# A change to a kernel

A Trainium2 kernel in raw Bass. Each change is traced through the code before it is run; then its result is given, and at the end why.

## The inputs

From the reference program:

~~~python
D_MODEL = 2048
BATCH = 1
SEQ = 256
DEPTH = 2
GRID_W = 64
CTX_LEN = 256
GLA_HEADS = 4
GLA_DK = 128
GLA_DV = 256
GATE_RANK = 16
GATE_NORM = 16.0
CHUNK = 64
FN_GROUPS = 4
FN_GROUP_W = 256
MIX_W = GLA_HEADS * GLA_DV + FN_GROUPS * FN_GROUP_W
Q_OFF = 0
K_OFF = Q_OFF + GLA_HEADS * GLA_DK
V_OFF = K_OFF + GLA_HEADS * GLA_DK
R_OFF = V_OFF + GLA_HEADS * GLA_DV
ZF_OFF = R_OFF + GLA_HEADS * GLA_DV
ZB_OFF = ZF_OFF + GATE_RANK
F_OFF = ZB_OFF + GATE_RANK
IN_W = F_OFF + FN_GROUPS * FN_GROUP_W
D_CONV = D_MODEL
CONV_W = 31
D_FF = -(-8 * D_MODEL // (3 * 256)) * 256
EPS = 1e-6
kernel_name = 'hybrid_gla_fnet_conformer_dit_block'
_drawn_inputs = setup_inputs
def setup_inputs(seed: int = 0) -> dict:
    key = jax.random.key(seed)
    ks = iter(jax.random.split(key, 40))
    nrm = lambda shape, scale: jax.random.normal(next(ks), shape, jnp.float32) * scale
    D = D_MODEL
    ne = (DEPTH + 1) // 2
    no = DEPTH // 2
    return {
        'x': nrm((BATCH, SEQ, D), 1.0),
        'c': nrm((BATCH, D), 1.0),
        'ctx': nrm((BATCH, CTX_LEN, D), 1.0),
        'c_ctx': nrm((D,), 1.0),
        'ada_w': nrm((DEPTH, D, 6 * D), 0.5 * D ** -0.5),
        'ada_b': nrm((DEPTH, 6 * D), 0.01),
        'norm_mix_g': 1.0 + nrm((DEPTH, D), 0.05),
        'norm_ffn_g': 1.0 + nrm((DEPTH, D), 0.05),
        'ffn_w_in': nrm((DEPTH, D, 2 * D_FF), D ** -0.5),
        'ffn_w_out': nrm((DEPTH, D_FF, D), D_FF ** -0.5),
        'gm_w_in': nrm((ne, D, IN_W), D ** -0.5),
        'gla_gate_w_fwd': nrm((ne, GATE_RANK, GLA_HEADS * GLA_DK), GATE_RANK ** -0.5),
        'gla_gate_b_fwd': nrm((ne, GLA_HEADS * GLA_DK), 0.1),
        'gla_gate_w_bwd': nrm((ne, GATE_RANK, GLA_HEADS * GLA_DK), GATE_RANK ** -0.5),
        'gla_gate_b_bwd': nrm((ne, GLA_HEADS * GLA_DK), 0.1),
        'gla_norm_g': 1.0 + nrm((ne, GLA_DV), 0.05),
        'gm_w_out': nrm((ne, MIX_W, D), MIX_W ** -0.5),
        'cv_w_pw1': nrm((no, D, 2 * D_CONV), D ** -0.5),
        'cv_b_pw1': nrm((no, 2 * D_CONV), 0.01),
        'cv_w_dw': nrm((no, CONV_W, D_CONV), CONV_W ** -0.5),
        'cv_b_dw': nrm((no, D_CONV), 0.01),
        'cv_ln_g': 1.0 + nrm((no, D_CONV), 0.05),
        'cv_ln_b': nrm((no, D_CONV), 0.01),
        'cv_w_pw2': nrm((no, D_CONV, D), D_CONV ** -0.5),
        'cv_b_pw2': nrm((no, D), 0.01),
        'final_norm_g': 1.0 + nrm((D,), 0.05),
    }
def setup_inputs(seed=0):
    import zlib
    import numpy as np
    out = dict(_drawn_inputs(seed))
    spreads = {}
    factors = {'ctx': 3.382,
     'c_ctx': 5.523,
     'ada_b': 4.196,
     'norm_mix_g': 3.053,
     'norm_ffn_g': 3.162,
     'gla_gate_b_fwd': 8.0,
     'gla_gate_b_bwd': 7.218,
     'gla_norm_g': 8.0,
     'cv_b_pw1': 49.854,
     'cv_b_dw': 38.326,
     'cv_ln_g': 22.947,
     'cv_ln_b': 176.197,
     'cv_b_pw2': 64.0}
    for name, (base, spread) in spreads.items():
        noise = np.random.default_rng([zlib.crc32(name.encode()), seed]).standard_normal(out[name].shape)
        drawn = base * np.exp(spread * noise) if base else spread * noise
        out[name] = __import__('jax').numpy.asarray(drawn.astype(out[name].dtype))
    for name, factor in factors.items():
        out[name] = (out[name] * factor).astype(out[name].dtype)
    return out
~~~

## The kernel

This version passes the check below. Parts that the changes do not touch are left out, as marked.

~~~python
from contextlib import ExitStack
import concourse.bass as bass
from concourse import mybir
F32 = mybir.dt.float32
F32R = mybir.dt.float32r
U32 = mybir.dt.uint32
ALU = mybir.AluOpType
ACT = mybir.ActivationFunctionType
P = 128
D = 2048
KC = D // P
SEQ = 256
TT = SEQ // P
HEADS, DK, DV, CHUNK, RANK = 4, 128, 256, 64, 16
FN_W = 256
NW = 512
KS = 4
Q_OFF, K_OFF, V_OFF, R_OFF, Z_OFF, F_OFF = 0, 512, 1024, 2048, 3072, 3104
# ... lines 19 to 21 left out
CONV_W = 31
# ... lines 23 to 44 left out
    def at(self, more=0):
        return self.n + more if self.it is None else self.it * self.per + (self.n + more)
# ... lines 47 to 60 left out
def program(nc, x, c, ctx, c_ctx, ada_w, ada_b, norm_mix_g, norm_ffn_g, ffn_w_in, ffn_w_out, gm_w_in,
            gate_w_f, gate_b_f, gate_w_b, gate_b_b, gla_norm_g, gm_w_out, cv_w_pw1, cv_b_pw1, cv_w_dw,
            cv_b_dw, cv_ln_g, cv_ln_b, cv_w_pw2, cv_b_pw2, final_norm_g, pos_embed, matrices, dft, out):
    with ExitStack() as stack:
        def sb(name, shape, dt=F32, on=stack):
            return on.enter_context(nc.sbuf_tensor(name, shape, dt))
        def sem(name):
            return stack.enter_context(nc.semaphore(name))
        w_raw = sb("w_raw", [P, 4, KS * NW])
        w_hi = sb("w_hi", [P, 2, KS * NW], F32R)
        w_lo = sb("w_lo", [P, 2, KS * NW], F32R)
        ada_raw = sb("ada_raw", [P, 2, KS * NW])
        a_hi = sb("a_hi", [P, KC, SEQ], F32R)
        a_lo = sb("a_lo", [P, KC, SEQ], F32R)
        mats = sb("mats", [P, M_END])
        ones = sb("ones", [P, P])
        mod = sb("mod", [P, 2 * 6 * KC, 2])
        vecs = sb("vecs", [P, V_END])
        w_dw = sb("w_dw", [P, KC, 32])
        c_pad = sb("c_pad", [P, KC, 32])
        ada_rows = sb("ada_rows", [P, NW])
        ssq = sb("ssq", [P, 8])
        rstd = sb("rstd", [P, 8])
        gain = sb("gain", [P, KC])
        gain_ctx = sb("gain_ctx", [P, KC])
        gla_g = sb("gla_g", [P, DV])
        arena0 = sb("arena0", [P, 20 * 256])
        with ExitStack() as early:
            ac_hi = sb("ac_hi", [P, KC, SEQ], F32R, early)
            ac_lo = sb("ac_lo", [P, KC, SEQ], F32R, early)
        with ExitStack() as late:
            hid_hi = sb("hid_hi", [P, KS, SEQ], F32R, late)
            hid_lo = sb("hid_lo", [P, KS, SEQ], F32R, late)
        arena1 = sb("arena1", [P, 32 * 256])
        arena2 = sb("arena2", [P, 28 * 256])
        def part(arena, kib, *shape):
            n = 1
            for d in shape:
                n *= d
            flat = arena[:, int(kib * 256):int(kib * 256) + n]
            if len(shape) == 1:
                return flat
            names = "abcd"[:len(shape)]
            return flat.rearrange(f"p ({' '.join(names)}) -> p {' '.join(names)}",
                                  **{k: v for k, v in zip(names[1:], shape[1:])})
        x_in = part(arena0, 0, TT, D)
        ctx_in = part(arena2, 0, TT, D)
        pe_in = part(arena1, 0, TT, D)
        dw_stage = part(arena1, 16, D)
        vec_stage = part(arena1, 24, 3, P)
        a32_mix = part(arena2, 16, 2, 2, SEQ)
        k_tok = part(arena0, 0, TT, 512)
        v_tok = part(arena0, 4, TT, 1024)
        g_tok = part(arena0, 12, TT, 2, 512)
        kc_tok = part(arena2, 0, TT, 512)
        vc_tok = part(arena2, 4, TT, 1024)
# ... lines 117 to 123 stand in the diff
        k_tail = part(arena1, 16, TT, 2, 512)
        qT = part(arena1, 24, HEADS, SEQ)
        kT = part(arena1, 28, HEADS, SEQ)
        r_tok = part(arena2, 0, TT, 1024)
        f_tok = part(arena2, 8, TT, 1024)
        qd = part(arena2, 16, 2, SEQ)
        ki = part(arena2, 18, 2, SEQ)
        states = part(arena2, 20, 2, 3, DV)
        att = part(arena2, 26, 2, TT, P)
        dec = part(arena1, 15.5, 2, 4)
        dft_cs = part(arena0, 16, 2, 512)
        o_tmp = part(arena1, 12, TT, DV)
        o_dump = part(arena1, 14, DV)
        fn_cs = part(arena2, 0, 2, 2, 512)
        h = part(arena0, 0, TT, D)
        sg = part(arena0, 16, TT, NW)
        pe_out = part(arena1, 16, TT, D)
        gate_bc = part(arena1, 8, D)
        acc = part(arena1, 16, TT, D)
        conv_v = part(arena1, 16, KC, SEQ)
        uT = part(arena2, 0, KC, SEQ + 2 * HALO)
        sq = part(arena2, 0, KC, SEQ)
        b2_row = part(arena2, 0, D)
        fin_g = part(arena2, 0, D)
        b1_row = part(arena1, 8, 2, NW)
        hid_tok = part(arena2, 18, TT, NW)
        a32_ffn = part(arena2, 22, 2, 2, SEQ)
        prod = part(arena2, 22, 4, SEQ)
        pool_acc = part(arena2, 26, SEQ)
        pool_acc2 = part(arena2, 27, SEQ)
        mean_bc = part(arena2, 26, SEQ)
        rstd_bc = part(arena2, 27, SEQ)
        diag = part(arena2, 18, NW)
        A = [stack.enter_context(nc.psum_tensor(f"A{n}", [P, 512], F32)) for n in range(4)]
        O = [stack.enter_context(nc.psum_tensor(f"O{n}", [P, 512], F32)) for n in range(2)]
        T = stack.enter_context(nc.psum_tensor("T", [P, 512], F32))
        AD = stack.enter_context(nc.psum_tensor("AD", [P, 512], F32))
        w_landed = [sem(f"w_landed{n}") for n in range(4)]
        ada_landed = [sem(f"ada_landed{n}") for n in range(2)]
        pw1_ada_landed = [sem(f"pw1_ada_landed{n}") for n in range(2)]
        start_landed = [sem(f"start_landed{n}") for n in range(5)]
        NAMES = """hi_ready lo_ready w_used ada_used rows_copied a_full tile_done a_free o_full o_free t_full
            t_free small_landed mats_landed x_landed ctx_landed cleared c_ready dve_step act_step x_ready
            ssq_ready hn_ready a32_even hi_done gain_ready z_ready w2_cleared w2_landed log_ready g_ready
            exp_ready qk_ready qd_ready att_ready sig_ready osq_ready gated dft_landed recip_ready y_hi root_ready h_landed
            diag_ready sg_ready hid_hi_ready h_ready b1_landed u_ready piece_done prod_ready prod_added conv_dve
            xc_ready sq_ready yn_ready ln_hi ln_lo b2_landed fin_landed result_ready stored start_used
            ada_summed""".split()
        (hi_ready, lo_ready, w_used, ada_used, rows_copied, a_full, tile_done, a_free, o_full, o_free, t_full,
         t_free, small_landed, mats_landed, x_landed, ctx_landed, cleared, c_ready, dve_step, act_step, x_ready,
         ssq_ready, hn_ready, a32_even, hi_done, gain_ready, z_ready, w2_cleared, w2_landed, log_ready, g_ready,
# ... lines 175 to 182 left out
        def modc(layer, what, which=0):
# ... lines 184 to 234 left out
        def next_ada_slab(eng, U, src):
# ... lines 236 to 244 left out
            dst = ada_raw[:, n % 2, :].rearrange("p (k n) -> p k n", k=KS)
            eng.dma_start(dst, src).then_inc(ada_arrival(U)[0], 16)
# ... lines 247 to 249 left out
        def _(sp):
            S = Tally()
            def load(src):
# ... lines 253 to 256 left out
                dst = w_raw[:, S.n % 4, :].rearrange("p (k n) -> p k n", k=src.shape[1])
                sp.dma_start(dst, src).then_inc(w_landed[S.n % 4], 16)
# ... lines 259 to 357 left out
        def _(pool):
# ... lines 359 to 379 left out
            def add_products(first, last):
                for n in range(first, last):
                    start = 0 if n < CONV_W else CONV_W
                    dst = pool_acc if n < CONV_W else pool_acc2
# ... lines 384 to 386 left out
                    if n == start + 1:
                        nc.gpsimd.tensor_tensor(dst, prod[:, start % 4, :], prod[:, n % 4, :], ALU.add).then_inc(prod_added, 2)
                        C.n += 2
                    else:
                        pool.wait_ge(prod_added, C.at())
                        nc.gpsimd.tensor_tensor(dst, dst, prod[:, n % 4, :], ALU.add).then_inc(prod_added, 1)
# ... lines 393 to 400 left out
        def _(pe):
            S, A_, O_, T_ = Tally(), Tally(), Tally(), Tally()
            U = Tally()
            G, V = Tally(), Tally()
# ... lines 405 to 411 left out
            def take_o():
                if O_.n >= 2:
                    pe.wait_ge(o_free, O_.at(-1))
                O_.n += 1
                return O[(O_.n - 1) % 2]
# ... lines 417 to 431 left out
            def slab(banks, sources, k0, first, last, seeded=False, take=take_a):
                pe.wait_ge(lo_ready, S.at(1))
                for n, (hi, lo, tile) in enumerate(sources):
# ... lines 435 to 491 left out
            pe.wait_ge(mats_landed, 16)
            pe.wait_ge(small_landed, 16 * 13)
            bank = take_t()
            for slot, n in ((0, P), (1, P), (2, V_END - 2 * P)):
                mm = nc.tensor.transpose(bank[:, slot * P:slot * P + n], vec_stage[0:n, slot, :], ident[0:n, 0:n])
            mm.then_inc(t_full, 1)
            bank = take_t()
            for k in range(KC):
                mm = nc.tensor.transpose(bank[:, 32 * k:32 * k + 32], dw_stage[0:32, k * P:(k + 1) * P],
                                         ident[0:32, 0:32])
            mm.then_inc(t_full, 1)
            pe.wait_ge(c_ready, 1)
            for n in range(START_SLABS):
                q = n % 4
                if q == 0 and n > 0:
                    pe.wait_ge(rows_copied, n // 4)
                pe.wait_ge(start_landed[n % 5], 16 * (n // 5 + 1))
                for k in range(KS):
                    mm = nc.tensor.matmul(AD[32 * k:32 * k + 32, :], c_pad[:, KS * q + k, :],
                                          START_RING[n % 5][:, k * NW:(k + 1) * NW], start=q == 0,
                                          stop=q == 3, tile_position=(0, 32 * k))
                mm.then_inc(start_used, 1)
                if q == 3:
                    G.n += 1
                    pending[0] = "pe"
                    ada_turn()
                if n % 8 == 7:
                    pairs = (n // 8 * 2, n // 8 * 2 + 1)
                    norm_turn(x_in, hn_ready, 2, pairs)
                    norm_turn(ctx_in, hn_ready, 4, pairs)
            lat = [(a_hi, a_lo, t) for t in range(TT)]
            both = lat + [(ac_hi, ac_lo, t) for t in range(TT)]
            pe.wait_ge(lo_ready, S.at(1))
            pe.wait_ge(a_free, A_.at())
            for n, (hi, lo) in enumerate(((a_hi, a_lo), (ac_hi, ac_lo))):
                bank = take_a()
                for k in range(KC):
                    wh = w_hi[:, S.n % 2, k * P:(k + 1) * P]
                    wl = w_lo[:, S.n % 2, k * P:(k + 1) * P]
                    nc.tensor.matmul(bank[:, 0:SEQ], wh, hi[:, k, :], start=k == 0, stop=False)
                    nc.tensor.matmul(bank[:, 0:SEQ], wh, lo[:, k, :], start=False, stop=False)
                    mm = nc.tensor.matmul(bank[:, 0:SEQ], wl, hi[:, k, :], start=False, stop=k == KC - 1)
                mm.then_inc(tile_done if n == 0 else w_used, 1)
            S.n += 1
            def gate_pre(n):
                t, d = n // 2, n % 2
                bank = take_o()
# ... lines 539 to 545 stand in the diff
                        near = mat(M_BEFORE_ALL if d else M_AFTER_ALL)
                        far = t == d
                        mm = nc.tensor.matmul(bank[:, :], near, gc_tok[:, t, d, :], start=True, stop=not far)
                        if far:
                            mm = nc.tensor.matmul(bank[:, :], mat(M_ALL), gc_tok[:, 1 - t, d, :], start=False, stop=True)
                        mm.then_inc(o_full, 1)
            def ctx_states():
                pe.wait_ge(o_free, O_.at())
                for hd in range(HEADS):
                    bank = take_o()
                    for d in range(2):
                        for t in range(TT):
                            mm = nc.tensor.matmul(bank[:, d * DV:(d + 1) * DV], kc_tail[:, t, d, hd * DK:(hd + 1) * DK],
                                                  vc_tok[:, t, hd * DV:(hd + 1) * DV], start=t == 0, stop=t == 1)
                    mm.then_inc(o_full, 1)
            def lat_tails():
                for t in range(TT):
                    for d in range(2):
                        bank = take_o()
                        nc.tensor.matmul(bank[:, :], mat(M_BEFORE if d else M_AFTER), g_tok[:, t, d, :],
                                         start=True, stop=True).then_inc(o_full, 1)
            def turn_qk():
                for src in (q_tok, k_tok):
                    for t in range(TT):
                        bank = take_t()
                        for hd in range(HEADS):
                            mm = nc.tensor.transpose(bank[:, hd * P:(hd + 1) * P], src[:, t, hd * DK:(hd + 1) * DK], ident)
                        mm.then_inc(t_full, 1)
            def head_sums(hd):
                bank = take_t()
                for d in range(2):
                    for t in range(TT):
                        mm = nc.tensor.matmul(bank[:, d * SEQ + t * P:d * SEQ + (t + 1) * P],
                                              g_tok[:, t, d, hd * DK:(hd + 1) * DK], mat(M_INC_B if d else M_INC_F),
                                              start=True, stop=True)
                mm.then_inc(t_full, 1)
            def head_scores(hd):
                bank = take_t()
                for d in range(2):
                    for t in range(TT):
                        n = (d * TT + t) * P
                        mm = nc.tensor.matmul(bank[:, n:n + P], ki[:, d, t * P:(t + 1) * P], qd[:, d, t * P:(t + 1) * P],
                                              start=True, stop=True)
                mm.then_inc(t_full, 1)
            def head_update(hd, m):
                for d in range(2):
                    bank = take_o()
# ... lines 593 to 597 left out
            def head_out(hd):
                pe.wait_ge(t_free, T_.at())
                pe.wait_ge(o_free, O_.at())
# ... lines 601 to 615 left out
            for n, (what, _, shared) in enumerate(MIX):
# ... lines 617 to 655 left out
            def fnet(g):
# ... lines 657 to 662 left out
                pe.wait_ge(o_free, O_.at())
# ... lines 664 to 702 left out
            def ffn(layer, diags):
# ... lines 704 to 717 left out
                steps = [(S, 12), (A_, 4), (O_, 8)] + ([(T_, 3), (U, 4), (V, 16)] if layer == 0 else [(T_, 2)])
# ... lines 719 to 806 left out
        def _(act):
            S, W, D_, F, T_, O_ = Tally(), Tally(), Tally(), Tally(), Tally(), Tally()
# ... lines 809 to 820 left out
                if last:
                    act.wait_ge(w_used, W.at())
                else:
                    act.wait_ge(tile_done, D_.at(1))
                    D_.n += 1
            def chained(ins):
                step[0] += 1
                ins.then_inc(act_step, 1)
                act.wait_ge(act_step, step[0])
            def root(v):
                R.n += 1
                act.wait_ge(recip_ready, R.n)
                nc.scalar.activation(v, v, ACT.Sqrt).then_inc(root_ready, 1)
            R = Tally()
            def sums_of_squares(src, dump, sem_, values, slot):
                for t in range(TT):
                    act.wait_ge(sem_, values[t])
                    nc.scalar.activation(dump[:, t, :], src[:, t, :], ACT.Square,
                                         accum_out=ssq[:, slot + t:slot + t + 1]).then_inc(ssq_ready, 1)
                root(rstd[:, slot:slot + TT])
            N = Tally()
            FREE = Tally()
            def norm_out(hi, add, a32, g=gain, pairs=range(KC // 2)):
                for j in pairs:
                    k = 2 * j + 1
                    act.wait_ge(a_full, F.at(1))
                    F.n += 1
                    if FREE.n >= 2:
                        act.wait_ge(a_free, FREE.n - 1)
                    N.n += 1
                    act.wait_ge(a32_even, N.n)
                    chained(nc.scalar.activation(a32[:, j % 2, 1, :], A[FREE.n % 4][:, SEQ:2 * SEQ], ACT.Identity,
                                                 bias=add[:, k:k + 1], scale=g[:, k:k + 1]))
                    nc.scalar.activation(hi[:, 2 * j:2 * j + 2, :], a32[:, j % 2, :, :], ACT.Copy).then_inc(hi_done, 1)
                    FREE.n += 1
            act.wait_ge(cleared, 3)
            nc.scalar.activation(c_pad[:, :, 0:2], vecs[:, V_C:V_C + 2 * KC].rearrange("p (w k) -> p k w", w=2),
                                 ACT.Silu).then_inc(c_ready, 1)
            sums_of_squares(x_in, pe_in, x_ready, (1, 2), 0)
            act.wait_ge(ctx_landed, 16)
            sums_of_squares(ctx_in, pe_in, x_ready, (2, 2), 2)
            split()
            for m in range(4):
                pairs = (2 * m, 2 * m + 1)
                act.wait_ge(gain_ready, 2 * (m + 1))
                norm_out(a_hi, modc(0, SHIFT_MIX), a32_mix, gain, pairs)
# ... lines 867 to 879 stand in the diff
                    for d in range(2):
                        act.wait_ge(o_full, O_.at(1))
                        nc.scalar.activation(dst[:, t, d, :], O[O_.n % 2][:, :], ACT.Exp).then_inc(exp_ready, 1)
                        O_.n += 1
            def head_exps(hd):
                act.wait_ge(t_full, T_.at(1))
                T_.n += 1
                both_d = T[:, :].rearrange("p (d s) -> p d s", d=2)
                nc.scalar.activation(qd, both_d, ACT.Exp)
                nc.scalar.activation(ki, both_d, ACT.Exp, scale=-1.0).then_inc(exp_ready, 1)
            def y_out(k0):
                act.wait_ge(t_full, T_.at(1))
                nc.scalar.activation(a_hi[:, k0:k0 + 2, :], T[:, :].rearrange("p (k s) -> p k s", k=2),
                                     ACT.Copy).then_inc(y_hi, 1)
                T_.n += 1
            ad = Ada()
            T_.n = 2 + START_UNITS
            ad.slabs = 4 * START_UNITS
            for n, (what, n0, shared) in enumerate(MIX):
                for q in range(KC // KS):
# ... lines 900 to 907 stand in the diff
                            if what == "r":
                                tile_ends(t == tiles - 1)
                                nc.scalar.activation(r_tok[:, t, n0 - R_OFF:n0 - R_OFF + NW], A[(A_MIX[n] + t) % 4][:, :],
                                                     ACT.Sigmoid).then_inc(sig_ready, 1)
                            elif t < tiles - 1:
                                D_.n += 1
                    if n == 3 and q == 0:
                        tails(kc_tail)
                    if n == 3 and q == 1:
                        O_.n += HEADS
                    if n == 3 and q == 2:
                        tails(k_tail)
                    if n == 4 and q == 0:
                        T_.n += 4
                    if n >= 4:
                        if q == 0:
                            head_exps(n - 4)
                        if q == 1:
                            T_.n += 1
                            O_.n += 2
                        if q == 2:
                            O_.n += 4
                        if q == 3:
                            act.wait_ge(a_full, F.at(1))
                            F.n += 1
                            if n > 4:
                                act.wait_ge(a_free, A_MIX[n - 1] + 3)
                            for t in range(TT):
                                if t == 1:
                                    act.wait_ge(osq_ready, TT * (n - 4) + 1)
                                nc.scalar.activation(o_dump, A[(A_MIX[n] + 2) % 4][:, t * DV:(t + 1) * DV], ACT.Square,
                                                     accum_out=ssq[:, 4 + t:5 + t]).then_inc(osq_ready, 1)
                            root(rstd[:, 4:4 + TT])
                    ad.work(ADA_MIX[4 * n + q])
            for j in range(4):
                y_out(2 * j)
            for m in range(4):
                for q in range(KC // KS):
                    split()
                    T_.n += ad.turned() + (q == 0)
                    if m == 0 and q < 2:
                        for g in (2 * q, 2 * q + 1):
                            O_.n += 2
                            y_out(8 + 2 * g)
                    ad.work(1)
                D_.n += 1
            T_.n += ad.turned()
            def ffn(layer):
# ... lines 956 to 969 left out
                def hidden_hi():
                    for t, bank in enumerate((T, AD)):
# ... lines 972 to 994 left out
            def conv_products(piece, b_col, first, last):
                for n in range(first, last):
# ... lines 997 to 1003 left out
                    dst = prod[:, n % 4:n % 4 + 1, :]
                    src = uT[:, piece(m), tap:tap + SEQ]
                    if n == 0:
                        nc.scalar.activation(dst, src, ACT.Identity, scale=w, bias=b_col).then_inc(prod_ready, 1)
                    else:
                        nc.scalar.activation(dst, src, ACT.Copy, scale=w).then_inc(prod_ready, 1)
# ... lines 1010 to 1041 left out
            for j in range(KC // 2):
# ... lines 1043 to 1045 left out
                for e in range(2):
                    k = 2 * j + e
                    chained(nc.scalar.activation(a32_ffn[:, j % 2, e, :], conv_v[:, k, :], ACT.Silu,
                                                 bias=vecs[:, V_LNB + k:V_LNB + k + 1], scale=vecs[:, V_LNG + k:V_LNG + k + 1]))
# ... lines 1050 to 1061 left out
        def _(dve):
            S, W, D_, F, T_, O_, FREE, OW = Tally(), Tally(), Tally(), Tally(), Tally(), Tally(), Tally(), Tally()
            G, SIG, SG, H, X = Tally(), Tally(), Tally(), Tally(), Tally()
            step, norms, ssqs = [0], [0], [0]
            W.n = -1
            def split():
# ... lines 1068 to 1071 left out
                nc.vector.tensor_tensor(w_lo[:, S.n % 2, :], w_raw[:, S.n % 4, :], w_hi[:, S.n % 2, :].bitcast(F32),
                                        ALU.subtract).then_inc(lo_ready, 1)
# ... lines 1074 to 1080 left out
            def chained(ins):
                step[0] += 1
                ins.then_inc(dve_step, 1)
                dve.wait_ge(dve_step, step[0])
# ... lines 1085 to 1087 left out
            def o_whole():
                OW.n += 1
                dve.wait_ge(o_full, OW.at())
                O_.n += 1
                return O[(O_.n - 1) % 2]
# ... lines 1093 to 1096 left out
            def ada_add(offset=None):
                t_whole()
                dst = mod[:, (G.n - 1) * 4:G.n * 4, :] if offset is None else mod[:, bass.ds(offset, 4), :]
                if G.it is None and not summed_by_dve(G.n - 1) or G.it is not None and not summed_by_dve(G.n):
                    turned = T[:, 0:8].rearrange("p (k w) -> p k w", w=2)
                else:
                    dst, turned = dst[:, :, 0:1], T[:, 0:4].rearrange("p (k w) -> p k w", w=1)
                nc.vector.tensor_tensor(dst, dst, turned, ALU.add).then_inc(t_free, 1)
# ... lines 1105 to 1135 left out
            def inverse_rms(slot, n, width):
                chained(nc.vector.tensor_scalar(rstd[:, slot:slot + n], ssq[:, slot:slot + n], 1.0 / width, EPS, ALU.mult, ALU.add))
                inverse_root(rstd[:, slot:slot + n])
            def normed(dst, src, slot):
# ... lines 1140 to 1142 left out
                for t in range(TT):
                    nc.vector.tensor_scalar(dst[:, t, :], src[:, t, :], rstd[:, slot + t:slot + t + 1], None,
                                            ALU.mult).then_inc(hn_ready, 1)
            def set_gain(layer, what, g0, which=0, k0=0, k1=KC):
                dst = gain_ctx if which else gain
                nc.vector.scalar_tensor_tensor(out=dst[:, k0:k1], in0=modc(layer, what, which)[:, k0:k1], scalar=1.0,
# ... lines 1149 to 1151 left out
            def norm_out(hi, lo, add, a32, g=gain, pairs=range(KC // 2)):
                def lo_part(j):
                    X.n += 1
                    dve.wait_ge(hi_done, X.n)
                    nc.vector.tensor_tensor(lo[:, 2 * j:2 * j + 2, :], a32[:, j % 2, :, :], hi[:, 2 * j:2 * j + 2, :].bitcast(F32),
                                            ALU.subtract).then_inc(a_free, 1)
# ... lines 1158 to 1178 left out
            def residual(t, m, last):
# ... lines 1180 to 1183 left out
                ins = nc.vector.tensor_tensor(h[:, t, cols], h[:, t, cols], sg[:, t, :], ALU.add)
                if last:
                    ins.then_inc(h_ready, 1)
            nc.vector.memset(dw_stage[0:32, :], 0.0).then_inc(cleared, 1)
            nc.vector.memset(w2[0:2 * RANK + 1, :, :], 0.0).then_inc(w2_cleared, 1)
            nc.vector.memset(ones[:, :], 1.0)
            nc.vector.memset(z_aug[0:2 * RANK + 1, :], 1.0)
            nc.vector.memset(c_pad[:, :, :], 0.0).then_inc(cleared, 1)
            t_whole()
            nc.vector.tensor_copy(vecs[:, :], T[:, 0:V_END]).then_inc(t_free, 1)
            dve.wait_ge(t_free, 1)
            for w in range(2):
                for layer, v0 in ((0, V_ADAB0), (1, V_ADAB1)):
                    ins = nc.vector.tensor_copy(mod[:, layer * 6 * KC:(layer + 1) * 6 * KC, w], vecs[:, v0:v0 + 6 * KC])
            ins.then_inc(cleared, 1)
            t_whole()
            nc.vector.tensor_copy(w_dw[:, :, :], T[:, :].rearrange("p (k t) -> p k t", k=KC)).then_inc(t_free, 1)
            dve.wait_ge(x_landed, 32)
            for t in range(TT):
                nc.vector.tensor_tensor(x_in[:, t, :], x_in[:, t, :], pe_in[:, t, :], ALU.add).then_inc(x_ready, 1)
            normed(x_in, x_in, 0)
            normed(ctx_in, ctx_in, 2)
            for n, u in enumerate(START_ORDER):
                ada_copy(start_used, 4 * (n + 1))
                ada_add(4 * u)
                if n == 0:
                    split()
                if n % 2 == 1:
                    dve.wait_ge(t_free, T_.at())
                    k0, pairs = (n // 2) * KS, (n - 1, n)
                    set_gain(0, SCALE_MIX, V_MIXG, 0, k0, k0 + KS)
                    set_gain(0, SCALE_MIX, V_MIXG, 1, k0, k0 + KS)
                    norm_out(a_hi, a_lo, modc(0, SHIFT_MIX), a32_mix, gain, pairs)
                    norm_out(ac_hi, ac_lo, modc(0, SHIFT_MIX, 1), a32_mix, gain_ctx, pairs)
            split()
            dve.wait_ge(c_ready, 1)
            for n in range(2):
                if n == 0:
                    dve.wait_ge(tile_done, D_.at(1))
                    D_.n += 1
                else:
                    dve.wait_ge(w_used, 1)
                nc.vector.tensor_copy(z_aug[0:2 * RANK, n * SEQ:(n + 1) * SEQ], freed()[0:2 * RANK, 0:SEQ]).then_inc(a_free, 1)
            E = Tally()
            def log_gate(n):
                t, d = n // 2, n % 2
# ... lines 1230 to 1237 stand in the diff
                        o_whole()
                        E.n += 1
                        dve.wait_ge(exp_ready, E.n)
                        nc.vector.tensor_tensor(dst[:, t, d, :], dst[:, t, d, :], keys[:, t, :], ALU.mult).then_inc(o_free, 1)
            def head_decays(hd):
                t_whole()
                E.n += 1
                dve.wait_ge(exp_ready, E.n)
                nc.vector.tensor_copy(dec[:, 0, :], qd[:, 0, :].rearrange("p (c s) -> p c s", s=CHUNK)[:, :, CHUNK - 1])
                chained(nc.vector.tensor_copy(dec[:, 1, :], qd[:, 1, :].rearrange("p (c s) -> p c s", s=CHUNK)[:, :, 0]))
                for d in range(2):
                    nc.vector.tensor_tensor(ki[:, d, :], ki[:, d, :], kT[:, hd, :], ALU.mult)
                    ins = nc.vector.tensor_tensor(qd[:, d, :], qd[:, d, :], qT[:, hd, :], ALU.mult)
                ins.then_inc(t_free, 1)
            def head_mask(hd):
                t_whole()
                for d in range(2):
                    for t in range(TT):
                        n = (d * TT + t) * P
                        ins = nc.vector.copy_predicated(att[:, d, t, :], mat(M_INC_B if d else M_INC_F).bitcast(U32),
                                                        T[:, n:n + P])
                ins.then_inc(t_free, 1)
            def head_state(hd, m):
                for d in range(2):
                    bank = o_whole()
                    dve.wait_ge(o_free, O_.at(-2) if m > 0 else O_.at(-1))
                    ch = 3 - m if d else m
                    old = ctx_state[:, hd, d, :] if m == 0 else states[:, d, m - 1, :]
                    ins = nc.vector.scalar_tensor_tensor(out=states[:, d, m, :], in0=old, scalar=dec[:, d, ch:ch + 1],
                                                         in1=bank[:, 0:DV], op0=ALU.mult, op1=ALU.add)
                    ins.then_inc(o_free, 1)
            def head_gate(hd):
                dve.wait_ge(a_full, F.at(1))
                F.n += 1
                dve.wait_ge(osq_ready, TT * (hd + 1))
                inverse_rms(4, TT, DV)
                bank = freed()
                for t in range(TT):
                    ins = nc.vector.scalar_tensor_tensor(out=o_tmp[:, t, :], in0=bank[:, t * DV:(t + 1) * DV],
                                                         scalar=rstd[:, 4 + t:5 + t], in1=gla_g[:, :], op0=ALU.mult, op1=ALU.mult)
                ins.then_inc(a_free, 1)
                dve.wait_ge(a_free, FREE.at())
                for t in range(TT):
                    dst = r_tok[:, t, hd * DV:(hd + 1) * DV]
                    nc.vector.tensor_tensor(dst, dst, o_tmp[:, t, :], ALU.mult).then_inc(gated, 1)
            ad.slabs = 4 * START_UNITS
            for n, (what, n0, shared) in enumerate(MIX):
                for q in range(KC // KS):
                    split()
                    if ad.turned():
                        ada_add()
                    if n == 0:
                        log_gate(2 * q)
                        log_gate(2 * q + 1)
                    if q == 3:
                        tiles = 2 * TT if shared else TT
                        assert FREE.n == A_MIX[n]
                        for t in range(tiles):
                            tile_ends(t == tiles - 1)
                            bank = freed()
                            if what == "k":
                                ins = nc.vector.tensor_copy((k_tok if t < TT else kc_tok)[:, t % TT, :], bank[:, :])
                            elif what == "v":
                                ins = nc.vector.tensor_copy((v_tok if t < TT else vc_tok)[:, t % TT, n0 - V_OFF:n0 - V_OFF + NW], bank[:, :])
                            elif what == "q":
                                ins = nc.vector.tensor_scalar(q_tok[:, t, :], bank[:, :], DK ** -0.5, None, ALU.mult)
                            elif what == "r":
                                SIG.n += 1
                                dve.wait_ge(sig_ready, SIG.n)
                                dst = r_tok[:, t, n0 - R_OFF:n0 - R_OFF + NW]
                                ins = nc.vector.tensor_tensor(dst, dst, bank[:, :], ALU.mult)
                            else:
# ... lines 1310 to 1317 stand in the diff
                        for hd in range(HEADS):
                            nc.vector.tensor_copy(ctx_state[:, hd, :, :].rearrange("p d v -> p (d v)"),
                                                  o_whole()[:, :]).then_inc(o_free, 1)
                    if n == 3 and q == 2:
                        tails(k_tail, k_tok)
                    if n == 4 and q == 0:
                        for dst in (qT, kT):
                            for t in range(TT):
                                t_whole()
                                nc.vector.tensor_copy(dst[:, :, t * P:(t + 1) * P],
                                                      T[:, :].rearrange("p (k s) -> p k s", k=HEADS)).then_inc(t_free, 1)
                    if n >= 4:
                        hd = n - 4
                        if q == 0:
                            head_decays(hd)
                        if q == 1:
                            head_mask(hd)
                            head_state(hd, 0)
                        if q == 2:
                            head_state(hd, 1)
                            head_state(hd, 2)
                        if q == 3:
                            head_gate(hd)
                    if shared:
                        ada_sum(ADA_MIX[4 * n + q])
                        ad.work(ADA_MIX[4 * n + q])
                    elif ad.work(ADA_MIX[4 * n + q]):
                        ada_copy()
            Y = Tally()
            def y_lo(k0):
                t_whole()
                Y.n += 1
                dve.wait_ge(y_hi, Y.n)
                nc.vector.tensor_tensor(a_lo[:, k0:k0 + 2, :], T[:, :].rearrange("p (k s) -> p k s", k=2),
                                        a_hi[:, k0:k0 + 2, :].bitcast(F32), ALU.subtract).then_inc(t_free, 1)
            def fnet(g):
                for dc in range(2):
                    bank = o_whole()
                    nc.vector.tensor_copy(fn_cs[:, g % 2, dc, 0:SEQ], bank[:, 0:SEQ])
                    nc.vector.tensor_scalar(fn_cs[:, g % 2, dc, SEQ:2 * SEQ], bank[:, SEQ:2 * SEQ], -1.0, None,
                                            ALU.mult).then_inc(o_free, 1)
                y_lo(8 + 2 * g)
            for j in range(4):
                y_lo(2 * j)
            diagonal(0, GATE_MIX, 0)
            for m in range(4):
                for q in range(KC // KS):
# ... lines 1365 to 1372 left out
                    if m == 0 and q == 3:
                        dve.wait_ge(h_landed, 32)
                        for t in range(TT):
                            ins = nc.vector.tensor_tensor(h[:, t, :], h[:, t, :], pe_out[:, t, :], ALU.add)
                        chained(ins)
# ... lines 1378 to 1385 left out
            def ffn(layer):
# ... lines 1387 to 1392 left out
                def block_in(offset):
                    for n in range(8):
# ... lines 1395 to 1399 left out
                        if n == 7:
                            for t in range(TT):
# ... lines 1402 to 1404 left out
                                ins = nc.vector.tensor_tensor(hid_tok[:, t, :], A[2 + t][:, :], sg[:, t, :], ALU.mult)
# ... lines 1406 to 1410 left out
                def hidden_lo():
                    for t, bank in enumerate((T, AD)):
# ... lines 1413 to 1415 left out
                        nc.vector.tensor_tensor(hid_lo[:, :, t * P:(t + 1) * P], bank[:, :].rearrange("p (k s) -> p k s", k=KS),
                                                hid_hi[:, :, t * P:(t + 1) * P].bitcast(F32), ALU.subtract).then_inc(t_free, 1)
                def o_ends(t):
                    tile_ends(t == TT - 1)
                    O_.n += 1
                    return O[t]
                block_in(None)
                hidden_lo()
                steps = [(S, 12), (W, 12), (D_, 6), (SG, 2), (FREE, 4), (H, 2), (O_, 8)]
                steps += [(T_, 3), (U, 4), (V, 16), (G, 1)] if layer == 0 else [(T_, 2)]
                for i in loop(dve, FB - 1, *steps):
                    block_in(i * 4 + 24 * 4)
                    for m in range(4):
                        split()
                        for t in range(TT):
                            cols = slice(m * NW, (m + 1) * NW)
                            bank = o_ends(t)
                            nc.vector.tensor_tensor(acc[:, t, cols], acc[:, t, cols], bank[:, :], ALU.add).then_inc(o_free, 1)
                    hidden_lo()
                diagonal(layer, GATE_FFN, 0)
                for m in range(4):
                    split()
                    for t in range(TT):
                        cols = slice(m * NW, (m + 1) * NW)
                        bank = o_ends(t)
                        nc.vector.tensor_tensor(acc[:, t, cols], acc[:, t, cols], bank[:, :], ALU.add).then_inc(o_free, 1)
                        dve.wait_ge(o_free, O_.at())
# ... lines 1443 to 1445 left out
                        chained(nc.vector.tensor_tensor(acc[:, t, cols], acc[:, t, cols], gate_bc[:, cols], ALU.mult))
                        ins = nc.vector.tensor_tensor(h[:, t, cols], h[:, t, cols], acc[:, t, cols], ALU.add)
# ... lines 1448 to 1457 left out
            def taps(piece, b_col, first, last, order=CONV_LIST):
                for n in range(first, last):
# ... lines 1460 to 1462 left out
                    dst, src = conv_v[:, p, :], uT[:, p, tap:tap + SEQ]
                    if n == 0:
                        dve.wait_ge(t_free, T_.at())
                    if tap == 0:
                        nc.vector.tensor_scalar(dst, src, w, b_col(m), ALU.mult, ALU.add).then_inc(conv_dve, 1)
                    else:
                        before = n - order.index((m, tap - 1))
                        dve.wait_ge(conv_dve, C.at(1 - before))
                        nc.vector.scalar_tensor_tensor(out=dst, in0=src, scalar=w, in1=dst, op0=ALU.mult,
# ... lines 1472 to 1477 left out
            def pw1_block(offsets, before, piece, b_col):
                for n in range(8):
# ... lines 1480 to 1487 left out
                    if n == 7:
                        for t in range(TT):
# ... lines 1490 to 1492 left out
                            ins = nc.vector.tensor_tensor(hid_tok[:, t, :], A[t][:, :], sg[:, t, :], ALU.mult)
# ... lines 1494 to 1529 left out
            nc.vector.tensor_scalar(mean_bc, bank[:, 0:SEQ], 1.0 / D, None, ALU.mult).then_inc(o_free, 1)
            dve.wait_ge(o_free, O_.at())
            for g in range(4):
                v = conv_v[:, KS * g:KS * (g + 1), :]
                nc.vector.tensor_tensor(v, v, over_channels(mean_bc), ALU.subtract).then_inc(xc_ready, 1)
            bank = o_whole()
            nc.vector.tensor_scalar(rstd_bc, bank[:, 0:SEQ], 1.0 / D, EPS, ALU.mult, ALU.add).then_inc(o_free, 1)
            dve.wait_ge(o_free, O_.at())
# ... lines 1538 to 1543 left out
            for j in range(KC // 2):
                dve.wait_ge(ln_hi, j + 1)
                nc.vector.tensor_tensor(a_lo[:, 2 * j:2 * j + 2, :], a32_ffn[:, j % 2, :, :],
                                        a_hi[:, 2 * j:2 * j + 2, :].bitcast(F32), ALU.subtract).then_inc(ln_lo, 1)
# ... lines 1548 to 1568 left out
            for t in range(TT):
                chained(nc.vector.tensor_scalar(h[:, t, :], h[:, t, :], rstd[:, t:t + 1], None, ALU.mult))
# ... lines 1571 to 1596 left out
def kernel(**inputs):
# ... lines 1598 to 1607 left out
    for i, (shape, dtype) in enumerate(_OUTS):
# ... lines 1609 to 1613 left out
~~~

## The check

Each version is built for the chip and then run in the instruction-level simulator with its race detector on. The run must end, and the outputs must be finite and agree with the reference within bounds. A version can fail by a data race, a semaphore race, a deadlock, NaN or inf, wrong values, a read of memory that it has not written, or a refusal by the build. The simulator fills memory that was never written with NaN and refuses most reads of bytes that still belong to an earlier tile.

## Change 1, to the kernel above

~~~diff
--- before.py
+++ after.py
@@ -117,7 +117,7 @@
         gc_tok = part(arena2, 12, TT, 2, 512)
         z_aug = part(arena2, 20, 2 * SEQ)
         w2 = part(arena2, 22, 2, 512)
-        gate_tmp = part(arena2, 26, 512)
+        gate_log = part(arena1, 0, 8, 512)
         ctx_state = part(arena1, 0, HEADS, 2, DV)
         kc_tail = part(arena1, 8, TT, 2, 512)
         q_tok = part(arena1, 8, TT, 512)
@@ -539,7 +539,7 @@
                 nc.tensor.matmul(bank[:, :], z_aug[0:2 * RANK + 1, t * P:(t + 1) * P], w2[0:2 * RANK + 1, d, :],
                                  start=True, stop=True).then_inc(o_full, 1)
             def ctx_tails():
-                pe.wait_ge(o_free, O_.at())
+                pe.wait_ge(g_ready, 2)
                 for t in range(TT):
                     for d in range(2):
                         bank = take_o()
@@ -867,13 +867,9 @@
                 norm_out(ac_hi, modc(0, SHIFT_MIX, 1), a32_mix, gain_ctx, pairs)
             split()
             D_.n += 1
-            def log_gates(n):
+            def gate_abs(n):
                 act.wait_ge(o_full, O_.at(1))
-                if n > 0:
-                    act.wait_ge(o_free, n)
-                chained(nc.scalar.activation(gate_tmp, O[O_.n % 2][:, :], ACT.Abs))
-                chained(nc.scalar.activation(gate_tmp, gate_tmp, ACT.Exp, scale=-1.0))
-                nc.scalar.activation(gate_tmp, gate_tmp, ACT.Ln, bias=1.0).then_inc(log_ready, 1)
+                nc.scalar.activation(gate_log[:, n, :], O[O_.n % 2][:, :], ACT.Abs).then_inc(log_ready, 1)
                 O_.n += 1
             def tails(dst):
                 for t in range(TT):
@@ -900,8 +896,13 @@
                     split()
                     T_.n += ad.turned()
                     if n == 0:
-                        log_gates(2 * q)
-                        log_gates(2 * q + 1)
+                        gate_abs(2 * q)
+                        gate_abs(2 * q + 1)
+                    if n == 1 and q == 0:
+                        act.wait_ge(log_ready, 8)
+                        chained(nc.scalar.activation(gate_log, gate_log, ACT.Exp, scale=-1.0))
+                    if n == 1 and q == 1:
+                        nc.scalar.activation(gate_log, gate_log, ACT.Ln, bias=1.0).then_inc(log_ready, 1)
                     if q == 3:
                         tiles = 2 * TT if shared else TT
                         for t in range(tiles):
@@ -1230,8 +1231,13 @@
                 dst = (g_tok[:, t, d, :] if t < TT else gc_tok[:, t - TT, d, :])
                 bank = o_whole()
                 dve.wait_ge(log_ready, n + 1)
-                nc.vector.scalar_tensor_tensor(out=dst, in0=bank[:, :], scalar=0.0, in1=gate_tmp, op0=ALU.min,
-                                               op1=ALU.subtract).then_inc(o_free, 1)
+                nc.vector.tensor_scalar(dst, bank[:, :], 0.0, None, ALU.min).then_inc(o_free, 1)
+            def finish_log_gates():
+                dve.wait_ge(log_ready, 9)
+                dve.wait_ge(o_free, 8)
+                for n, g in enumerate((g_tok, gc_tok)):
+                    flat = g.rearrange("p t d k -> p (t d) k")
+                    nc.vector.tensor_tensor(flat, flat, gate_log[:, 4 * n:4 * n + 4, :], ALU.subtract).then_inc(g_ready, 1)
             def tails(dst, keys):
                 for t in range(TT):
                     for d in range(2):
@@ -1310,8 +1316,9 @@
                                 ins = nc.vector.tensor_copy(f_tok[:, t, n0 - F_OFF:n0 - F_OFF + NW], bank[:, :])
                             ins.then_inc(a_free, 1)
                     if n == 0 and q == 3:
-                        dve.wait_ge(o_free, 8)
                         nc.vector.memset(att, 0.0)
+                    if n == 1 and q == 2:
+                        finish_log_gates()
                     if n == 3 and q == 0:
                         tails(kc_tail, kc_tok)
                     if n == 3 and q == 1:
~~~

### Trace

1. The hunks, in order.
   - `gate_tmp` (arena2, 26 to 28 KiB) goes. `gate_log` comes in at arena1 KiB 0, [8, 512] fp32 = 16 KiB.
   - PE `ctx_tails`: the wait `o_free, O_.at()` becomes `g_ready, 2`.
   - ACT `log_gates` becomes `gate_abs`: one Abs per gate into `gate_log[:, n, :]`, one `log_ready` each. The `o_free` wait goes.
   - ACT loop: Exp over all of `gate_log` at n == 1, q == 0. Ln at n == 1, q == 1, with the ninth `log_ready`.
   - DVE `log_gate`: min(bank, 0) into `g_tok` or `gc_tok`, `o_free` +1. New `finish_log_gates` subtracts `gate_log` and increments `g_ready` twice.
   - DVE loop: `wait_ge(o_free, 8)` before the `att` memset goes. `finish_log_gates` is called at n == 1, q == 2.

2. Arithmetic. The former result was min(z,0) - ln(1 + exp(-|z|)). The new steps are Abs, Exp with scale -1, Ln with bias 1.0, then the subtract. Index n = 2t + d: n = 0..3 is `g_tok` [t, d], n = 4..7 is `gc_tok` [t - 2, d]. The flattened "(t d)" with `gate_log[:, 4n:4n+4]` uses the same order. Both operands are [P, 4, 512]. The formula is kept.

3. O banks. Gate 0 is in O[0], gate 1 in O[1], gate 2 in O[0]. ACT waits `o_full`, reads, and increments `log_ready` on the Abs. DVE does `dve.wait_ge(log_ready, n + 1)` before its own read, then increments `o_free`. PE `take_o` waits `o_free` at(-1) before reusing a bank. For gate 2 that is the first free, which follows both reads. Gate 7 works the same way with bank O[1]. No two engines meet in one bank.

4. `log_ready` counts. ACT alone adds 8, then 1 on Ln. Exp waits for 8, so all eight Abs writes have completed. `chained` makes Exp complete before Ln is issued. DVE waits 9, and `o_free` 8 covers its own eight min writes. `g_ready` reaches 2 only when both subtracts are done, and PE waits for 2 before reading `gc_tok`. `lat_tails` and `head_sums` read `g_tok` later in PE order, so they are covered too. Among the printed lines nothing else increments `g_ready`.

5. Removed waits. Does the `att` memset (arena2, 26 to 28 KiB) still need `o_free` 8? That wait protected `gate_tmp`, in the same bytes. `gate_tmp` is gone, and w2 ends at 26 KiB. The memset has no reader left to outrun.

6. Who else holds arena1, 0 to 16 KiB? By name: `pe_in` (the Square dumps), `ctx_state` 0 to 8, `kc_tail` 8 to 16, `q_tok` 8 to 12. The Square dumps precede `root`, whose wait on `recip_ready` follows DVE's use of the sums. `kc_tail` is first written at n == 3, q == 0, after the subtract at n == 1, q == 2. By these names alone the region looks free.

7. Is arena1 its own memory? The allocations read:
   `with ExitStack() as early:` / `ac_hi = sb(..., early)` / `ac_lo = sb(..., early)`
   then `late` with `hid_hi` and `hid_lo`, then `arena1 = sb("arena1", [P, 32 * 256])`.
   Each `with` block closes before arena1 is allocated, so the space of `ac_hi` and `ac_lo` is given back. `ac_hi` is 16 * 256 * 4 = 16 KiB and `ac_lo` the same: 32 KiB in all, exactly arena1's size. `hid_hi` and `hid_lo` take 4 KiB each, which matches `gate_bc` at 8 KiB and `acc` at 16 KiB starting above them.

8. Could they be separate after all? Known sizes in KiB: w_raw 32, w_hi 16, w_lo 16, ada_raw 16, a_hi 16, a_lo 16, arena0 20, arena1 32, arena2 28 = 192. Then mod 1.5, w_dw 2, c_pad 2, ada_rows 2, gla_g 1 and ones 0.5 give 201, before mats, vecs and the small tensors. The Trainium skill's SBUF page gives about 208 KiB usable. Another 32 KiB for `ac_hi` and `ac_lo` would not fit. They share bytes with what is allocated after them, and on a stack-like allocation `ac_hi` is arena1 0 to 16 and `ac_lo` is 16 to 32.

9. When is `ac_hi` live? It is written in the start phase by `norm_out(ac_hi, ...)`. PE reads it for the z product and, through `both = lat + [(ac_hi, ac_lo, t) ...]`, for shared MIX blocks. Those are the k and v blocks: `tiles = 2 * TT if shared else TT`, with `kc_tok` and `vc_tok` filled from the extra tiles. `vc_tok` is 1024 wide and each block 512, so k and v need three shared blocks. The passing code writes `kc_tail` and `ctx_state` in arena1 only at n == 3, after them. The exact MIX order is left out, but contexts are needed by `ctx_states` around n == 3, so n = 0, 1, 2 fit the shared blocks.

10. First trips. `gate_log[:, 0, :]` is arena1 elements 0 to 511, the bytes of `ac_hi[:, 0:2, :]`; slot 1 covers channels 2 and 3. At n = 0, q = 0, ACT waits only `o_full` for the gate matmul, then writes. PE reads `ac_hi` channels 0 to 3 in this same slab. The order of `gate_pre` against the slab is in left-out lines, but these channels are read again at n = 1, q = 0 and at n = 2, q = 0, and by then they hold |z|.

11. Middle trip, n = 1, q = 0. ACT runs `split()`, then waits `log_ready` 8, then Exp writes all of 0 to 16 KiB. The PE slab for that q starts on `lo_ready`, which the DVE split raises. Neither waits for the other: Exp waits on no PE signal for this slab, and the slab waits on none from Exp. ACT writes the bytes PE streams as `ac_hi`. Ln at q == 1 repeats this against channels 4 to 7.

12. Last trip, n = 2. The subtract is over, yet `ac_hi` still holds the logs in place of the normalised context, so the second v half is computed from wrong data even with perfect ordering.

13. Weighing. The gate formula, the O banks and the semaphore counts are sound. The fault is the home of `gate_log`: arena1's first 16 KiB belong to `ac_hi` until the shared blocks end. That gives unordered ACT writes against PE reads at n = 1, and wrong context keys and values besides. The race detector is on during the run, while values are compared at its end, so the data race should be met first.

Verdict before the run: it fails with a data race (chance of passing: 4 in 100).

### Result

The version failed with a data race.

~~~text
RaceCondition: Single-core race (core 0)
READ(ac_hi) without proper synchronization with prior op WRITE(arena1) which is Activation instruction #55, but this READ is only synchronized with Activation instructions through #53.
Prior Instruction I-6867 : ACT Activation wait:S[log_ready]>=8 out=[dt.float32@arena1_set:[[8192, 128], [1, 4096]]] in=[dt.float32@arena1_set:[[8192, 128], [1, 4096]], 0, -1, 0] func=ActivationFunctionType.Exp  update:S[act_step]++1
Current Instruction I-1934 :  PE Matmult wait:S[a_free]>=21 out=[dt.float32@A0_set:[[512, 128], [1, 512]]] in=[dt.float32r@w_hi_set+2048:[[4096, 128], [1, 512]], dt.float32r@ac_hi_set:[[4096, 128], [1, 128]]] start_tensor_calc=True stop_tensor_calc=False tile_size=(128, 128) tile_position=(0, 0) 
~~~

## Trying a fix

Step 11 found this: the prior Exp I-6867, Activation #55, writes all 4096 `arena1` elements; PE's current matmul I-1934 reads `ac_hi`, synchronized only through #53. Waits cannot cure step 12's corruption, so `gate_log` needs other bytes: `v_tok` and `vc_tok`, likely idle until n == 1, q == 3.

~~~diff
--- before.py
+++ after.py
@@ -118,5 +118,5 @@
         z_aug = part(arena2, 20, 2 * SEQ)
         w2 = part(arena2, 22, 2, 512)
-        gate_log = part(arena1, 0, 8, 512)
+        gate_log = (part(arena0, 4, 4, 512), part(arena2, 4, 4, 512))
         ctx_state = part(arena1, 0, HEADS, 2, DV)
         kc_tail = part(arena1, 8, TT, 2, 512)
@@ -870,5 +870,5 @@
             def gate_abs(n):
                 act.wait_ge(o_full, O_.at(1))
-                nc.scalar.activation(gate_log[:, n, :], O[O_.n % 2][:, :], ACT.Abs).then_inc(log_ready, 1)
+                nc.scalar.activation(gate_log[n // 4][:, n % 4, :], O[O_.n % 2][:, :], ACT.Abs).then_inc(log_ready, 1)
                 O_.n += 1
             def tails(dst):
@@ -901,7 +901,10 @@
                     if n == 1 and q == 0:
                         act.wait_ge(log_ready, 8)
-                        chained(nc.scalar.activation(gate_log, gate_log, ACT.Exp, scale=-1.0))
+                        for logs in gate_log:
+                            chained(nc.scalar.activation(logs, logs, ACT.Exp, scale=-1.0))
                     if n == 1 and q == 1:
-                        nc.scalar.activation(gate_log, gate_log, ACT.Ln, bias=1.0).then_inc(log_ready, 1)
+                        for logs in gate_log:
+                            ins = nc.scalar.activation(logs, logs, ACT.Ln, bias=1.0)
+                        ins.then_inc(log_ready, 1)
                     if q == 3:
                         tiles = 2 * TT if shared else TT
@@ -1238,5 +1241,6 @@
                 for n, g in enumerate((g_tok, gc_tok)):
                     flat = g.rearrange("p t d k -> p (t d) k")
-                    nc.vector.tensor_tensor(flat, flat, gate_log[:, 4 * n:4 * n + 4, :], ALU.subtract).then_inc(g_ready, 1)
+                    nc.vector.tensor_tensor(flat, flat, gate_log[n], ALU.subtract).then_inc(g_ready, 1)
+                dve.wait_ge(g_ready, 2)
             def tails(dst, keys):
                 for t in range(TT):
~~~

Each 8 KiB half fills 4 to 12 KiB of its arena, clear of `g_tok` and `gc_tok`. `x_in` and `ctx_in` were transposed before the gates. Only the second Ln raises `log_ready`, to 9; the `g_ready` wait orders both subtracts before the value copies. No space is added. The main risk is the left-out MIX order: a value block at n == 0 would overwrite logs; keys likely come first. Chance of passing: 84 in 100.

The patched version passed the check.

The Exp in the message writes the first 4096 of the 8192 elements that `arena1` has per partition, not all of `arena1`. The pass confirms that `gate_log` works in its new homes; the patched version was not run on a chip. The patch cures the fault and keeps one Abs per gate and the batched Exp and Ln, now two instructions each. The choice of home rested on the left-out `MIX` order, a guess the pass supports. The need for the added `dve.wait_ge(g_ready, 2)` is not proven.

## Why change 1 failed

The rule that decides is allocation reuse plus lifetime: a tensor whose `with` block has closed gives its bytes to later allocations, while the instructions traced afterwards still use it. The bytes of `arena1` that `ac_hi` or `ac_lo` shares may therefore not be written between that tensor's first write and its last read; `pe_in` uses such bytes before the first write. The rule comes from the code, and the message confirms the overlap and the missing order.

Before the change, `gate_tmp` lay in arena2 at 26 to 28 KiB, outside those bytes, and the gate logs touched nothing in `arena1`. A chip would be harmed: the bytes are truly shared, and ordering alone would still feed logs to the matmuls.

The trace in hindsight. Steps 7 and 11 decided it.

Step 6 lists the region's holders as `pe_in`, `ctx_state`, `kc_tail`, `q_tok`. `o_tmp`, `o_dump`, `dec`, `gate_bc` and `b1_row` also lie in 0 to 16 KiB, though all appear to be used later.

Step 10 says of the reads at n = 1 and n = 2 "by then they hold |z|". By n = 2 they hold the result of Ln, as step 12 has it.

Step 13 counts wrong context keys as given, which is not shown. If the keys are the block at n = 0 and each gate product follows the slab of its q, every Abs lands after the keys' reads of those bytes; the message reports a race only with the later Exp.

The 201 KiB sum in step 8 recounts; its placement of `ac_hi` at arena1's start was inferred, and the message confirms the overlap. Steps 9 and 10 rested on left-out lines (`MIX`, `gate_pre`). The wrong values of step 12 were not run alone; the patched version passes the comparison of values.

To carry over. When a scratch buffer moves into an arena, check the tensors whose scoped allocation closed before that arena was allocated as well as the arena's named parts, and find the span from first write to last read of each over every engine.
